# A change to a kernel

A Trainium2 kernel in Tile for eight cores. Each change is traced through the code before it is run; then its result is given, and at the end why.

## The inputs

From the reference program:

~~~python
D_MODEL = 1024
BATCH = 1
SEQ = 512
DEPTH = 2
N_MIXERS = 4
EXPAND = 2
D_INNER = EXPAND * D_MODEL
NORM_EPS = 1e-6
ROPE_THETA = 10000.0
Q_BLOCK = 128
A_HEADS = 16
A_HEAD_DIM = D_INNER // A_HEADS
A_IDX_HEADS = 16
A_IDX_DIM = 64
A_TOPK_MAX = 256
A_SPLITS = (A_HEADS * A_HEAD_DIM, A_HEAD_DIM, A_HEAD_DIM, A_IDX_HEADS * A_IDX_DIM, A_IDX_DIM, A_IDX_HEADS, D_INNER)
B_HEADS = 16
B_HEAD_DIM = D_INNER // B_HEADS
B_CONFIGS = ((128, 1), (512, 4), (2048, 16))
C_HEADS = 8
C_QK_DIM = D_MODEL // C_HEADS
C_V_DIM = D_INNER // C_HEADS
C_CHUNK = 128
C_SPLITS = (C_HEADS * C_QK_DIM, C_HEADS * C_QK_DIM, D_INNER, D_INNER)
D_HEADS = 16
D_K_DIM = D_INNER // D_HEADS
D_V_DIM = D_INNER // D_HEADS
D_CHUNK = 64
kernel_name = "hybrid_dsa_dilated_retnet_hgrn2_trunk"
_drawn_inputs = setup_float32
def setup_float32(seed: int = 0) -> dict:
    key = jax.random.key(0)
    ks = jax.random.split(key, 13)
    a_cols = sum(A_SPLITS)
    c_cols = sum(C_SPLITS)
    na, nb_, nc, nd = (_n_layers_of(m) for m in range(N_MIXERS))
    def w(k, shape, fan_in):
        return jax.random.normal(k, shape, jnp.float32) * (fan_in ** -0.5)
    return {
        "x": jax.random.normal(ks[0], (BATCH, SEQ, D_MODEL), jnp.float32),
        "norm_g": 1.0 + 0.02 * jax.random.normal(ks[1], (DEPTH, D_MODEL), jnp.float32),
        "final_g": 1.0 + 0.02 * jax.random.normal(ks[2], (D_MODEL,), jnp.float32),
        "a_w_in": w(ks[3], (na, D_MODEL, a_cols), D_MODEL),
        "a_w_out": w(ks[4], (na, D_INNER, D_MODEL), D_INNER),
        "b_w_in": w(ks[5], (nb_, D_MODEL, 4 * D_INNER), D_MODEL),
        "b_w_out": w(ks[6], (nb_, D_INNER, D_MODEL), D_INNER),
        "c_w_in": w(ks[7], (nc, D_MODEL, c_cols), D_MODEL),
        "c_w_out": w(ks[8], (nc, D_INNER, D_MODEL), D_INNER),
        "d_w_in": w(ks[9], (nd, D_MODEL, 4 * D_INNER), D_MODEL),
        "d_w_out": w(ks[10], (nd, D_INNER, D_MODEL), D_INNER),
        "hgrn_lb_logits": 0.5 * jax.random.normal(ks[11], (DEPTH, D_INNER), jnp.float32),
    }
def setup_float32(seed=0):
    import zlib
    import numpy as np
    out = dict(_drawn_inputs(seed))
    spreads = {}
    factors = {'norm_g': 4.63, 'final_g': 2.786}
    for name, (base, spread) in spreads.items():
        noise = np.random.default_rng([zlib.crc32(name.encode()), seed]).standard_normal(out[name].shape)
        drawn = base * np.exp(spread * noise) if base else spread * noise
        out[name] = __import__('jax').numpy.asarray(drawn.astype(out[name].dtype))
    for name, factor in factors.items():
        out[name] = (out[name] * factor).astype(out[name].dtype)
    return out
def setup_inputs():
    return {k: jnp.asarray(v).astype(jnp.bfloat16) for k, v in setup_float32(0).items()}
~~~

## The kernel

This version passes the check below. Parts that the changes do not touch are left out, as marked.

~~~python
import numpy as np
import ml_dtypes
import concourse.bass as bass
from concourse import mybir
from concourse.libnrt import ArmIdentity
from concourse.kernels.custom_comms.operand import get_peer_info
F32 = mybir.dt.float32
F16 = mybir.dt.float16
BF = mybir.dt.bfloat16
ALU = mybir.AluOpType
ACT = mybir.ActivationFunctionType
AX = mybir.AxisListType
G = [list(range(8))]
ET = mybir.EngineType
ENG = {ET.PE, ET.Activation, ET.DVE, ET.Pool}
NR = 5
WS = 1024.0
def input_shard_spec():
    return {}
def _tables():
    f = (10000.0 ** (-np.arange(0, 128, 2) / 128.0)).astype(np.float32)
    t = np.arange(512).astype(np.float32)
# ... lines 23 to 54 left out
    for p in range(128):
        j = p % 32
        iqrot[p, 0] = ci[tn, j]
        iqrot[p, 1] = si[tn, j] if p < 64 else -si[tn, j]
    rot1 = np.zeros((128, 2, 512), np.float16)
    for p in range(128):
        rot1[p, 0] = c[tk, p % 64]
        rot1[p, 1] = s[tk, p % 64]
    b1 = np.zeros((128, 512), np.float16)
    tau = tk[:128]
    for blk in range(4):
        d = 128 * (3 - blk) + tau[:, None] - tau[None, :]
        m = (d >= 0) * ((d <= 128).astype(int) + (d % 4 == 0) + (d % 16 == 0))
        v = np.where(m > 0, np.log(np.maximum(m, 1)), -60000.0)
        b1[:, blk * 128:(blk + 1) * 128] = -v
    misc = np.zeros((128, 776), np.float32)
    for b in range(4):
        for r in range(8):
            for il in range(16):
                p = r * 16 + il
                misc[16 * b + il, b * 128 + p] = 1.0
                misc[p, 512 + b * 64 + 16 * b + il] = 1.0
                misc[p, 768 + r] = 1.0
    bf = ml_dtypes.bfloat16
    return dict(own=own, qrot=qrot, cm=cm.astype(bf), iqrot=iqrot, rot1=rot1, b1=b1, misc=misc.astype(bf), ident=np.eye(128).astype(bf))
def kernel(tc, ins, outs):
    nc = tc.nc
    V, S, P, T, Q = nc.vector, nc.scalar, nc.gpsimd, nc.tensor, nc.sync
    tb = {k: nc.inline_tensor(v, name="tb_" + k) for k, v in _tables().items()}
    x = ins["x"][0]
    aw = ins["a_w_in"][0].rearrange("(k p) c -> p k c", p=128)
    awo = ins["a_w_out"][0].rearrange("(h p) c -> p h c", p=128)
    bw = ins["b_w_in"][0].rearrange("(k p) (g c) -> p k g c", p=128, g=4)
    bwo = ins["b_w_out"][0].rearrange("(h p) c -> p h c", p=128)
    out = outs[0][0]
    with tc.sbuf_pool(name="sb", bufs=1) as sb, tc.sbuf_pool(name="wk", bufs=2) as wk, \
            tc.psum_pool(name="ps", bufs=6) as ps, tc.psum_pool(name="pacc", bufs=2) as pacc:
        def bank(shape=(128, 512), dt=F32, name="p"):
            return ps.tile(list(shape), dt, tag="p", name=name)
        def abank(shape=(128, 512), dt=F32, name="o"):
            return pacc.tile(list(shape), dt, tag="o", name=name)
        share = {"fa0": "xin", "fa1": "xin1x", "wikf": "sz1x", "q1": "wq", "q2": "wz", "sz1": "zz", "th": "iqrot", "hgd0": "sqj", "hgd1": "wiqf",
                 "sz": "xT", "Sr": "iqd", "Sl": "qst", "hgF": "iqb", "h2s": "hs", "Sm": "iqa", "below": "iqb", "r1": "sz1x", "rz": "iqr", "fo": "xo",
                 "cs": "qd", "vT1": "qst", "v1": "zd", "htok": "wq", "h2": "zz", "qh10": "kall", "pTa": "xin1", "pTb": "wkv",
                 "m0": "wik", "m1": "wikh", "m2": "wikl", "xg": "xoh", "e00": "xoh", "e01": "iqh", "e10": "iql", "e11": "vall",
                 "qh00": "W2", "qh11": "kc", "oz10": "mb", "oz11": "cm",
                 "self_": "wiq", "qsw": "iqr", "iqp": "wiqh", "qr": "wiql", "oz": "wiq", "b1": "zst"}
        def st(shape, dt, name):
            return sb.tile(list(shape), dt, name=name, tag=share.get(name, name))
        def gate(tile_ap, dep_ap):
            P.tensor_copy(tile_ap, dep_ap)
        idb = st([128, 128], BF, "idb")
        gl = st([16, 128], BF, "gl")
        xo = st([64, 1024], BF, "xo")
        own = st([64, 244], F32, "own")
        xin = st([128, 4, 1024], BF, "xin")
        wkv = st([128, 8, 256], BF, "wkv")
        wik = st([128, 8, 80], BF, "wik")
        wiq = st([128, 8, 128], BF, "wiq")
        iqrot = st([128, 2, 512], F32, "iqrot")
        qrot = st([128, 2, 64], F32, "qrot")
        misc = st([128, 776], BF, "misc")
        cm = st([64, 512], BF, "cm")
        wq = st([128, 8, 256], BF, "wq")
        wz = st([128, 8, 256], BF, "wz")
        xr = x.rearrange("(a p) d -> p a d", p=128)
        Q.dma_start(out=idb[:], in_=tb["ident"][:, :])
        Q.dma_start(out=gl[:], in_=ins["norm_g"][:, :].rearrange("l (k p) -> (l k) p", p=128))
        Q.dma_start(out=xin[:, :, 0:512], in_=xr[:, :, 0:512])
        pid = Q.partition_id()
        Q.dma_start(out=wiq[:], in_=aw[:, :, bass.ds(pid * 128 + 2304, 128)])
        Q.dma_start(out=xo[:], in_=x.rearrange("(i c) d -> c i d", c=8)[bass.ds(pid, 1), :, :].rearrange("c i d -> (c i) d"))
        Q.dma_start(out=wik[:], in_=aw[:, :, 3328:3408])
        Q.dma_start(out=xin[:, :, 512:1024], in_=xr[:, :, 512:1024])
        Q.dma_start(out=wkv[:], in_=aw[:, :, 2048:2304])
        Q.dma_start(out=own[:], in_=tb["own"][bass.ds(pid, 1), :, :].rearrange("c i d -> (c i) d"))
        Q.dma_start(out=wq[:], in_=aw[:, :, bass.ds(pid * 256, 256)])
        Q.dma_start(out=iqrot[:], in_=tb["iqrot"][:, :, :])
        Q.dma_start(out=misc[:], in_=tb["misc"][:, :])
        Q.dma_start(out=qrot[:], in_=tb["qrot"][bass.ds(pid, 1), :, :, :].rearrange("c p a i -> (c p) a i"))
        Q.dma_start(out=wz[:], in_=aw[:, :, bass.ds(pid * 256 + 3408, 256)])
        Q.dma_start(out=cm[:], in_=tb["cm"][bass.ds(pid, 1), :, :].rearrange("c i d -> (c i) d"))
        id16 = st([128, 128], F16, "id16")
        idf = st([64, 64], F32, "idf")
        onesb = st([128, 128], BF, "onesb")
        ones16 = st([128, 128], F16, "ones16")
# ... lines 141 to 143 left out
        def warm(n):
            pw = bank()
            for _ in range(n):
                T.matmul(pw[:], ones16[:], wrm[:], start=True, stop=True)
        sq = st([64, 1024], F32, "sqj")
        ssq = st([64, 1], F32, "ssq")
# ... lines 150 to 163 left out
        with tc.manual_schedule(engines=ENG | {ET.SP}):
# ... lines 165 to 170 left out
            warm(2)
            pg = bank([128, 16], BF)
            T.transpose(pg[:], gl[:], idb[0:16, 0:16])
            def xpose(k):
                px = bank([128, 512], BF)
                for a in range(4):
                    T.transpose(px[:, a * 128:(a + 1) * 128], xin[:, a, k * 128:(k + 1) * 128], idb[:])
                S.copy(xT[:, k, :, :], px[:].rearrange("p (i c) -> p c i", c=8))
            for k in range(4):
                xpose(k)
# ... lines 181 to 183 left out
            P.tensor_copy(wikh[:], wikf[:])
            pxo = bank([128, 8, 64], BF)
            for k in range(8):
                T.transpose(pxo[:, k, :], xo[:, k * 128:(k + 1) * 128], idb[0:64, 0:64])
            warm(5)
            S.copy(xoT[:], pxo[:])
            S.activation(sq[:], xo[:], ACT.Square, accum_out=ssq[:])
            for t in range(2):
                V.tensor_tensor(wiqf[:].rearrange("p k (t h j) -> p k t h j", t=2, h=2)[:, :, t, :, :],
                                wiq[:].rearrange("p k (h t j) -> p k t h j", h=2, t=2)[:, :, t, :, :],
                                gs[:].unsqueeze(2).unsqueeze(3).to_broadcast([128, 8, 2, 32]), ALU.mult)
            for e in (slice(0, 4), slice(4, 8)):
                V.tensor_copy(wiqh[:, e, :], wiqf[:, e, :])
                V.tensor_tensor(wiql[:, e, :], wiqf[:, e, :], wiqh[:, e, :], ALU.subtract)
            for k in range(4, 8):
                xpose(k)
            V.tensor_scalar(ms[:], ssq[:], 1.0 / 1024, 1e-6, ALU.mult, ALU.add)
            P.tensor_tensor(rst[:], ms[:], mhalf[0:64, :], ALU.pow)
            V.tensor_tensor(wikl[:], wikf[:], wikh[:], ALU.subtract)
            V.tensor_tensor(xoh[:], xoT[:], gf[:, 0, :].unsqueeze(2).to_broadcast([128, 8, 64]), ALU.mult)
            piq = abank()
            def iqmm(k):
                for j, w_ in enumerate((wiqh, wiql)):
                    T.matmul(piq[:], w_[:, k, :], xT[:, k, :, :], start=(k == 0 and j == 0), stop=(k == 7 and j == 1))
            for k in range(4):
                iqmm(k)
            pk2 = bank([64, 80])
            n = 0
            for k in range(8):
# ... lines 213 to 216 left out
            S.mul(iwr[:], pk2[:, 64:80], 1.0 / WS)
            pk = bank([64, 256])
            for k in range(8):
                T.matmul(pk[:], xoh[:, k, :], wkv[:, k, :], start=(k == 0), stop=(k == 7))
            for k in range(4, 8):
                iqmm(k)
# ... lines 223 to 227 left out
            def rope_tok(dst, src, cos, sin, d, nm):
                ta = st([64, 2 * d], F32, nm + "a")
                tb_ = st([64, 2 * d], F32, nm + "b")
                cb = cos.unsqueeze(1).to_broadcast([64, 2, d])
                V.tensor_tensor(ta[:].rearrange("p (t j) -> p t j", t=2), src.rearrange("p (t j) -> p t j", t=2), cb, ALU.mult)
                V.tensor_tensor(tb_[:, 0:d], src[:, d:2 * d], sin, ALU.mult)
                V.tensor_tensor(tb_[:, d:2 * d], src[:, 0:d], sin, ALU.mult)
                V.tensor_tensor(dst[:, 0:d], ta[:, 0:d], tb_[:, 0:d], ALU.subtract)
                V.tensor_tensor(dst[:, d:2 * d], ta[:, d:2 * d], tb_[:, d:2 * d], ALU.add)
            ikr = st([64, 64], F32, "ikr")
            rope_tok(ikr, pk2[:, 0:64], ro[:, 128:160], ro[:, 160:192], 32, "ri")
# ... lines 239 to 245 left out
            for k in range(6):
                S.activation(wg[:, 0, k, :], wq[:, k, :], ACT.Copy, scale=gf[:, 0, k:k + 1])
            pkt = bank([128, 3, 64], F16)
            for a in range(3):
                T.transpose(pkt[:, a, :], kst[:, a, :], id16[0:64, 0:64])
            kT = st([128, 3, 64], F16, "kT")
            S.copy(kT[:], pkt[:])
            for k in range(6, 8):
                S.activation(wg[:, 0, k, :], wq[:, k, :], ACT.Copy, scale=gf[:, 0, k:k + 1])
            kall = st([128, 8, 3, 64], F16, "kall")
            vall = st([128, 4, 128], F16, "vall")
            iqd = st([128, 2, 8, 64], F16, "iqd")
            ex1 = tc.collective(replica_groups=G, shared_outs=[kall[:], vall[:], iqd[:]], sems=3, stream="e1")
            cc = ex1.__enter__()
            if True:
                n1 = cc.remote_dma_broadcast_einops(kall[:], kT[:], remote_sem=cc.sems[0], repeat="R p a i -> S p R a i")
                n2 = cc.remote_dma_broadcast_einops(vall[:], vst[:], remote_sem=cc.sems[1], repeat="R (k i) f -> S (R i) k f", sizes=dict(k=4, i=16))
            for k in range(0, 2, 2):
                P.tensor_tensor(wg[:, 1, k:k + 2, :], wz[:, k:k + 2, :], gf[:, 0, k:k + 2].unsqueeze(2).to_broadcast([128, 2, 256]), ALU.mult)
            prr = bank([128, 64])
            T.matmul(prr[:], rst[:].to_broadcast([64, 128]), idf[:], start=True, stop=True)
            piw = bank([128, 4, 16])
            for b in range(4):
                T.matmul(piw[:, b, :], self_[:, b, :], iwr[:], start=True, stop=True)
            rrow = st([128, 64], F32, "rrow")
            ta = st([128, 512], F32, "iqa")
            tb2 = st([128, 512], F32, "iqb")
            iqr = st([128, 512], F32, "iqr")
            iqh = st([128, 8, 64], F16, "iqh")
            iql = st([128, 8, 64], F16, "iql")
            V.tensor_tensor(ta[:], piq[:], iqrot[:, 0, :], ALU.mult)
            V.tensor_tensor(tb2[0:64, :], piq[64:128, :], iqrot[64:128, 1, :], ALU.mult)
            V.tensor_tensor(tb2[64:128, :], piq[0:64, :], iqrot[0:64, 1, :], ALU.mult)
            V.tensor_tensor(iqr[:], ta[:], tb2[:], ALU.add)
            S.copy(iqh[:].rearrange("p c i -> p (c i)"), iqr[:])
            S.copy(rrow[:], prr[:])
            def do_iql():
                V.tensor_tensor(iql[:].rearrange("p c i -> p (c i)"), iqr[:], iqh[:].rearrange("p c i -> p (c i)"), ALU.subtract)
            iwm = st([128, 4, 2, 8], F32, "iwm")
            V.tensor_tensor(iwm[:], piw[:].rearrange("p b (r g) -> p b g r", g=2),
                            misc[:, 768:776].unsqueeze(1).unsqueeze(1).to_broadcast([128, 4, 2, 8]), ALU.mult)
            iwp = st([128, 4, 2], F32, "iwp")
            V.tensor_reduce(iwp[:], iwm[:], AX.X, ALU.add)
            iwh = st([128, 4, 2], F16, "iwh")
            V.tensor_copy(iwh[:], iwp[:])
# ... lines 291 to 295 left out
            for hl, src in ((0, iqh), (1, iql)):
# ... lines 297 to 300 left out
                for t in range(2):
                    tot += cc.remote_dma_broadcast_einops(
                        iqd[hl * 64 + t * 32:hl * 64 + t * 32 + 32, :, :, :], src[t * 64:t * 64 + 64, :, :],
                        remote_sem=cc.sems[2], rearrange="R (h j) S i -> S j h R i", sizes=dict(h=2, j=32))
            cc.wait_inc(cc.sems[0], n1, acquire=[kall[:]])
            cc.wait_inc(cc.sems[1], n2, acquire=[vall[:]])
            cc.wait_inc(cc.sems[2], tot, acquire=[iqd[:]])
            ex1.__exit__(None, None, None)
            qrs = st([128, 2, 64], F32, "qrs")
# ... lines 310 to 314 left out
            def proj(w_, dst, h, late=False):
                pq = bank([128, 512])
                for k in range(8):
                    T.matmul(pq[:], wg[:, w_, k, h * 128:(h + 1) * 128], xT[:, k, :, :], start=(k == 0), stop=(k == 7))
                ev = lambda: S.copy(dst[:, h, :, :].rearrange("p c i -> p (c i)"), pq[:])
                if late:
                    return ev
                ev()
            def a2a(dst, recv, nm):
                with tc.collective(replica_groups=G, shared_outs=[recv[:]], sems=1, stream=nm) as cc:
                    n1 = cc.remote_dma_broadcast_einops(recv[:], dst[:], remote_sem=cc.sems[0], rearrange="R p h S i -> S p R h i")
                    cc.wait_inc(cc.sems[0], n1, acquire=[recv[:]])
            proj(0, qst, 0)
            proj(0, qst, 1)
            a2a(qst, qd, "e2q")
            mb = st([128, 512], BF, "mb")
            P.memset(mb[64:128, :], 0.0)
            def kslot(tile, a, nb, lo=0, hi=128):
                return tile[lo:hi, :, a, :].rearrange("p r (k i) -> p k r i", k=4)[:, 0:nb, :, :]
            iqp = st([128, 2, 4, 8, 16], F16, "iqp")
# ... lines 335 to 344 left out
            def score(b, g):
                N = 128 * (b + 1)
                pr = bank([128, 512])
                T.matmul(pr[:, 0:N], iqp[:, g, b, :, :], kslot(kall, 1, b + 1), start=True, stop=False)
                T.matmul(pr[:, 0:N], iqp[:, g, b, :, :], kslot(kall, 2, b + 1), start=False, stop=True)
                rh = wk.tile([128, 512], F16, tag="rh", name="rh", bufs=3)
                S.activation(rh[:, 0:N], pr[:, 0:N], ACT.Relu)
                rl = wk.tile([128, 512], F16, tag="rl", name="rl", bufs=3)
                V.scalar_tensor_tensor(rl[:, 0:N], pr[:, 0:N], 0.0, rh[:, 0:N], ALU.max, ALU.subtract)
                rel[(b, g)] = (rh, rl)
            def ssum(n, b, g):
                N = 128 * (b + 1)
                rh, rl = rel[(b, g)]
                for e, r_ in enumerate((rh, rl)):
                    T.matmul(pscf[:, 0:N], W2[:, 2 * b + g, :, :], r_[:, 0:N], start=(n == 0 and e == 0), stop=(n == 7 and e == 1))
# ... lines 360 to 374 left out
            wo0 = [sb.tile([128, 4, 1024], BF, name="wo0", tag="wo%d" % j) for j in range(4)]
# ... lines 376 to 380 left out
            def load_wo0(js):
                for j, e in js:
                    Q.dma_start(out=wo0[j][:, e * 2:e * 2 + 2, :], in_=awo[:, j * 4 + e * 2:j * 4 + e * 2 + 2, :])
# ... lines 384 to 417 left out
            for r in range(NR):
# ... lines 419 to 428 left out
                V.scalar_tensor_tensor(thrs[:, r + 1, :], own[:, 226 + 3 * r:229 + 3 * r], lev[:, r:r + 1], td[:, r, :] if r else own[:, 211:214], ALU.mult, ALU.add)
            gate(wo0[2][0:1, 0, 0:1], zd[0:1, 0, 0, 0:1])
            load_wo0(wos[4:])
            for k in range(0, 8, 2):
                for e in range(2):
                    Q.dma_start(out=wl1[:, k + e, :, :], in_=bw[:, k + e, :, bass.ds(pid * 256, 256)])
            Q.dma_start(out=rot1[:], in_=tb["rot1"][:, :, :])
            Q.dma_start(out=b1[:], in_=tb["b1"][:, :])
            for e in range(2):
                Q.dma_start(out=gF[64 * e:64 * e + 64, :], in_=ins["final_g"][512 * e:512 * e + 512].unsqueeze(0).to_broadcast([64, 512]))
            zz = st([128, 16, 64], F32, "zz")
            P.tensor_tensor(zz[:], zd[:].rearrange("p r h i -> p (r h) i"), rrow[:].unsqueeze(1).to_broadcast([128, 16, 64]), ALU.mult)
            up = st([64, 1], F32, "up")
            V.tensor_scalar(up[:], thrs[:, NR, 0:1], 3.0 * 4.0 ** -(NR + 1), None, ALU.add)
            S.activation(junk2[:], Sn[:], ACT.Sign, bias=up[:], scale=-1.0, accum_out=cnt[:, NR, 0:1])
            below = st([64, 512], F32, "below")
            V.scalar_tensor_tensor(below[:], Sn[:], up[:], Sm[:], ALU.is_lt, ALU.mult)
# ... lines 446 to 453 left out
            th = st([128, 16, 64], F32, "th")
            S.activation(th[:], zz[:], ACT.Tanh, scale=0.5)
            sz = st([128, 16, 64], F32, "sz")
            P.tensor_tensor(sz[:], zz[:], th[:], ALU.mult)
            P.tensor_tensor(sz[:], sz[:], zz[:], ALU.add)
            idF = st([128, 128], F32, "idF")
            P.tensor_copy(idF[:], idb[:])
            oz = st([128, 16, 64], F16, "oz")
            pSs, pms, dns, dgs, pes, po0 = {}, {}, {}, {}, {}, {}
            def rows0(b):
                N = 128 * (b + 1)
                for g in range(2):
                    pS = bank([128, 512])
                    T.matmul(pS[:, 0:N], qr[:, b, g, :, :], kc[:, 0:b + 1, :], start=True, stop=False)
                    T.matmul(pS[:, 0:N], selb[:, b, g, :], mb[:, 0:N], start=False, stop=True)
                    pSs[(b, g)] = pS
            def soft0(b, mid=None):
                N = 128 * (b + 1)
                pms[b] = wk.tile([128, 2, 512], F16, tag="pm", name="pm", bufs=3)
                dns[b] = wk.tile([128, 2], F32, tag="dn", name="dn", bufs=4)
                for g in range(2):
                    mx = wk.tile([128, 1], F32, tag="mx0", name="mx0", bufs=8)
                    V.tensor_reduce(mx[:], pSs[(b, g)][:, 0:N], AX.X, ALU.max, negate=True)
                    S.activation(pms[b][:, g, 0:N], pSs[(b, g)][:, 0:N], ACT.Exp, bias=mx[:], accum_out=dns[b][:, g:g + 1])
                if mid:
                    mid()
            def diag0(b):
                rd = wk.tile([128, 2], F32, tag="rd", name="rd", bufs=2)
                V.reciprocal(rd[:], dns[b][:])
                dgs[b] = wk.tile([128, 2, 128], F16, tag="dgr", name="dgr", bufs=2)
                for g in range(2):
                    V.tensor_scalar(dgs[b][:, g, :], id16[:], rd[:, g:g + 1], None, ALU.mult)
            lates = []
            def late0():
                while lates:
                    lates.pop(0)()
            def tr0(b, engs, evs="SV"):
                pe = wk.tile([128, 4, 256], F16, tag="pe", name="pe", bufs=3)
                for n, k0 in enumerate(range(0, b + 1, 2)):
                    nk = min(2, b + 1 - k0)
                    pt = bank([128, 2, 256])
                    for k in range(k0, k0 + nk):
                        for g in range(2):
                            T.matmul(pt[:, k - k0, g * 128:(g + 1) * 128], pms[b][:, g, k * 128:(k + 1) * 128], dgs[b][:, g, :], start=True, stop=True)
                    eng = S.copy if engs[n] == "S" else V.tensor_copy
                    def ev(eng=eng, o=pe[:, k0:k0 + nk, :], i=pt[:, 0:nk, :]):
                        eng(o, i)
                    if engs[n] in evs:
                        ev()
                    else:
                        lates.append(ev)
                pes[b] = pe
            def pv0(b):
                j = b // 2
                if b % 2:
                    po0[j] = abank([128, 2, 256])
                for k in range(b + 1):
                    T.matmul(po0[j][:, b % 2, :], vall[:, k, :], pes[b][:, k, :], start=(k == 0), stop=(k == b))
            def v4(ap):
                return ap.rearrange("p b (h i) -> p b h i", i=16)
            def fin0(j):
                V.tensor_tensor(oz[:, :, 32 * j:32 * j + 32].rearrange("p h (b i) -> p b h i", b=2), v4(po0[j][:]), sz[:, :, 32 * j:32 * j + 32].rearrange("p h (b i) -> p b h i", b=2), ALU.mult)
# ... lines 516 to 543 left out
            r1 = st([128, 8, 64], F16, "r1")
            ex3 = tc.collective(replica_groups=G, shared_outs=[hgd[0][:], hgd[1][:], r1[:]], sems=5, stream="e3")
            cc = ex3.__enter__()
            for p in range(4):
                py = bank([128, 2, 64])
                two = slice(2 * p, 2 * p + 2)
                for k in range(2):
                    d = p * 2 + k
                    for h in range(16):
                        T.matmul(py[:, k, :], wo0[h // 4][:, h % 4, d * 128:(d + 1) * 128], oz[:, h, :], start=(h == 0), stop=(h == 15))
                for k in range(2):
                    d = p * 2 + k
                    V.scalar_tensor_tensor(hg[p][:, k, :], py[:, k, :], gf[:, 1, d:d + 1], xg[:, d, :], ALU.mult, ALU.add)
                V.tensor_tensor(hT[:, two, :], py[:], xoT[:, two, :], ALU.add)
                S.activation(hs[:, two, :], hT[:, two, :], ACT.Square)
                n1 = cc.remote_dma_broadcast_einops(hgd[p // 2][:, p % 2, :, :, :], hg[p][:], remote_sem=cc.sems[p], repeat="R p k i -> S p R k i")
            def hm(k):
                return hgd[k // 4][:, (k // 2) % 2, :, k % 2, :].rearrange("p r (k i) -> p k r i", k=4)
            pqk = {(g, 0): bank() for g in range(2)}
            def r1x(ks, h, g):
                for k in ks:
                    T.matmul(pqk[(g, h)][:], wl1[:, k, g, h * 128:(h + 1) * 128], hm(k), start=(k == 0), stop=(k == 7))
            def got(p):
                cc.wait_inc(cc.sems[p], n1, acquire=[hgd[p // 2][:, p % 2, :, :, :]])
            got(0)
            for g in range(2):
                r1x((0, 1), 0, g)
            pss = bank([64, 1])
            for k in range(8):
                T.matmul(pss[:], hs[:, k, :], onesb[:, 0:1], start=(k == 0), stop=(k == 7))
            m_ = st([64, 1], F32, "n1m")
            V.tensor_scalar(m_[:], pss[:], 1.0 / 1024, 1e-6, ALU.mult, ALU.add)
            r_ = st([64, 1], F32, "n1r")
            P.tensor_tensor(r_[:], m_[:], mhalf[0:64, :], ALU.pow)
            got(1)
            for g in range(2):
                r1x((2, 3), 0, g)
            pr_ = bank([128, 64])
            T.matmul(pr_[:], r_[:].to_broadcast([64, 128]), idf[:], start=True, stop=True)
            r1o = st([128, 64], F16, "n1rr")
            V.tensor_copy(r1o[:], pr_[:])
            n2 = cc.remote_dma_broadcast_einops(r1[:], r1o[:], remote_sem=cc.sems[4], repeat="R p i -> S p R i")
            for p in (2, 3):
                got(p)
                for g in range(2):
                    r1x((2 * p, 2 * p + 1), 0, g)
            cc.wait_inc(cc.sems[4], n2, acquire=[r1[:]])
            ex3.__exit__(None, None, None)
            wo1 = [sb.tile([128, 4, 1024], BF, name="wo1", tag="wo%d" % j) for j in range(4)]
            gate(wo1[0][0:1, 0, 0:1], r1[0:1, 0, 0:1])
            for j in range(4):
                for e in range(2):
                    Q.dma_start(out=wo1[j][:, e * 2:e * 2 + 2, :], in_=bwo[:, j * 4 + e * 2:j * 4 + e * 2 + 2, :])
            r1k = r1[:].rearrange("p r (k i) -> p k r i", k=4)
            cs = st([128, 2, 512], F16, "cs")
            for a in range(2):
                V.tensor_tensor(cs[:, a, :].rearrange("p (k r i) -> p k r i", k=4, r=8), rot1[:, a, :].rearrange("p (k r i) -> p k r i", k=4, r=8), r1k, ALU.mult)
            rz16 = st([128, 512], F16, "rz16")
            P.tensor_copy(rz16[:].rearrange("p (k r i) -> p k r i", k=4, r=8), r1k)
            qkh = {}
            def rope1(g, h, W=V):
                m = [st([128, 512], F16, "m%d" % (2 * g + j)) for j in range(2)]
                o_ = st([128, 512], F16, "qh%d%d" % (g, h))
                e = es[(g, h)]
                W.tensor_tensor(m[0][:], e[:], cs[:, 0, :], ALU.mult)
                W.tensor_tensor(m[1][:], e[:], cs[:, 1, :], ALU.mult)
                V.tensor_tensor(o_[0:64, :], m[0][0:64, :], m[1][64:128, :], ALU.subtract)
                V.tensor_tensor(o_[64:128, :], m[0][64:128, :], m[1][0:64, :], ALU.add)
                qkh[(g, h)] = o_
            es = {}
            def evac(g, h):
                e = st([128, 512], F16, "e%d%d" % (g, h))
                S.activation(e[:], pqk[(g, h)][:], ACT.Copy, scale=(-128.0 ** -0.5 if g == 0 else 1.0))
                es[(g, h)] = e
            evac(0, 0)
            evac(1, 0)
            pqk[(0, 1)] = bank()
            r1x(range(8), 1, 0)
            evac(0, 1)
            rt = st([128, 4], F32, "rt")
            v1 = st([128, 4, 256], F16, "v1")
            vT1 = st([128, 2, 512], F16, "vT1")
            pS1, pm1, dn1, dg1, po1 = {}, {}, {}, {}, {}
            oz1 = [st([128, 8, 64], F16, "oz1%d" % h) for h in range(2)]
            od = [st([128, 8, 64], F16, "od%d" % h) for h in range(2)]
            sz1 = st([128, 2, 512], F32, "sz1")
            pT1 = [st([128, 4, 512], F16, "pT" + "ab"[h]) for h in range(2)]
            def rows1(h):
                for b in (3, 2, 1, 0):
                    N = 128 * (b + 1)
                    pS = bank([128, 512])
                    T.matmul(pS[:, 0:N], qkh[(0, h)][:, b * 128:(b + 1) * 128], qkh[(1, h)][:, 0:N], start=True, stop=True)
                    pS1[(h, b)] = pS
            def soft1(h):
                dn1[h] = wk.tile([128, 4], F32, tag="dn1", name="dn1")
                for b in (3, 2, 1, 0):
                    N = 128 * (b + 1)
                    mx = wk.tile([128, 1], F32, tag="mx", name="mx", bufs=8)
                    jk = wk.tile([128, 512], F32, tag="pm", name="jk", bufs=3)
                    V.tensor_tensor_reduce(jk[:, 0:N], pS1[(h, b)][:, 0:N], b1[:, (3 - b) * 128:512], 1.0, 3e38, ALU.add, ALU.min, mx[:])
                    pm1[(h, b)] = wk.tile([128, 512], F16, tag=("rh", "rl")[b % 2], name="pm1", bufs=3)
                    S.activation(pm1[(h, b)][:, 0:N], jk[:, 0:N], ACT.Exp, scale=-1.0, bias=mx[:], accum_out=dn1[h][:, b:b + 1])
            def diag1(h, bs):
                lo_, n = min(bs), len(bs)
                rd = wk.tile([128, 4], F32, tag="rd1", name="rd1", bufs=4)
                V.reciprocal(rd[:, 0:n], dn1[h][:, lo_:lo_ + n])
                for b in bs:
                    dg1[(h, b)] = wk.tile([128, 128], F16, tag="dgr1", name="dgr1", bufs=8)
                    V.tensor_scalar(dg1[(h, b)][:], id16[:], rd[:, b - lo_:b - lo_ + 1], None, ALU.mult)
            def tr1(h, bs, eng):
                for b in bs:
                    pt = bank([128, 4, 128])
                    for k in range(b + 1):
                        T.matmul(pt[:, k, :], pm1[(h, b)][:, k * 128:(k + 1) * 128], dg1[(h, b)][:], start=True, stop=True)
                    (S.copy if eng[3 - b] == "S" else V.tensor_copy)(pT1[h][:, 0:b + 1, b * 128:(b + 1) * 128], pt[:, 0:b + 1, :])
            def vproj(h):
                pv = abank([128, 512])
                for k in range(8):
                    T.matmul(pv[:], wl1[:, k, 2, h * 128:(h + 1) * 128], hm(k), start=(k == 0), stop=(k == 7))
                S.copy(vT1[:, h, :], pv[:])
            def vtr(h):
                pv = bank([128, 4, 128], F16)
                for k2 in range(4):
                    T.transpose(pv[:, k2, :], vT1[:, h, k2 * 128:(k2 + 1) * 128], id16[:])
                for k2 in range(4):
                    S.activation(v1[:, k2, h * 128:(h + 1) * 128], pv[:, k2, :], ACT.Copy, scale=rt[:, k2:k2 + 1])
            zp = {}
            def zmm(h):
                zp[h] = bank([128, 512])
                for k in range(8):
                    T.matmul(zp[h][:], wl1[:, k, 3, h * 128:(h + 1) * 128], hm(k), start=(k == 0), stop=(k == 7))
            def zsilu(h):
                z1 = wk.tile([128, 512], F32, tag="pe", name="z1", bufs=3)
                V.tensor_tensor(z1[:], zp[h][:], rz16[:], ALU.mult)
                t1 = wk.tile([128, 512], F32, tag="t1", name="t1")
                S.activation(t1[:], z1[:], ACT.Tanh, scale=0.5)
                P.tensor_tensor(t1[:], t1[:], z1[:], ALU.mult)
                P.tensor_tensor(sz1[:, h, :], t1[:], z1[:], ALU.add)
            def pv1(h, bs):
                if h not in po1:
                    po1[h] = abank()
                for b in bs:
                    for k in range(b + 1):
                        T.matmul(po1[h][:, b * 128:(b + 1) * 128], v1[:, k, h * 128:(h + 1) * 128], pT1[h][:, k, b * 128:(b + 1) * 128], start=(k == 0), stop=(k == b))
            def fin1(h):
                V.tensor_tensor(oz1[h][:].rearrange("p c (k i) -> p k c i", k=4), po1[h][:].rearrange("p (k c i) -> p k c i", k=4, c=8),
                                sz1[:, h, :].rearrange("p (k c i) -> p k c i", k=4, c=8), ALU.mult)
                return cc4.remote_dma_broadcast_einops(od[h][:], oz1[h][:], remote_sem=cc4.sems[h], rearrange="R p S i -> S p R i")
            h2 = st([128, 4, 2, 64], F32, "h2")
            h2s = st([128, 4, 2, 64], BF, "h2s")
            fo = st([128, 512], BF, "fo")
            hv = hT[:].rearrange("p (h k) i -> p k h i", h=2)
            def wout1(h, a):
                py = bank([128, 2, 2, 64])
                for k in range(2):
                    for e in range(2):
                        d = e * 4 + 2 * a + k
                        for r in range(8):
                            T.matmul(py[:, k, e, :], wo1[r // 2][:, 2 * (r % 2) + h, d * 128:(d + 1) * 128], od[h][:, r, :], start=(r == 0), stop=(r == 7))
                V.tensor_tensor((hv if h == 0 else h2)[:, 2 * a:2 * a + 2, :, :], py[:], hv[:, 2 * a:2 * a + 2, :, :], ALU.add)
            ex4 = tc.collective(replica_groups=G, shared_outs=[od[0][:], od[1][:]], sems=2, stream="e4")
            cc4 = ex4.__enter__()
            rope1(0, 0)
            rope1(1, 0)
            prt = bank([128, 4])
            for k in range(4):
                T.matmul(prt[:, k:k + 1], rz16[:, k * 128:(k + 1) * 128], c16[:], start=True, stop=True)
            S.copy(rt[:], prt[:])
            pqk[(1, 1)] = bank()
            r1x(range(8), 1, 1)
            evac(1, 1)
            rows1(0)
            rope1(0, 1, P)
            soft1(0)
            zmm(0)
            vproj(0)
            rope1(1, 1)
            zsilu(0)
            rows1(1)
            diag1(0, (3, 2, 1, 0))
            soft1(1)
            tr1(0, (3, 2, 1, 0), "VVVV")
            zmm(1)
            vtr(0)
            zsilu(1)
            vproj(1)
            pv1(0, (3, 2, 1, 0))
            diag1(1, (3, 2, 1, 0))
            n1 = fin1(0)
            vtr(1)
            tr1(1, (3, 2, 1, 0), "SVSV")
            pv1(1, (3, 2, 1, 0))
            cc4.wait_inc(cc4.sems[0], n1, acquire=[od[0][:]])
            n2 = fin1(1)
            for a in range(2):
                wout1(0, a)
            cc4.wait_inc(cc4.sems[1], n2, acquire=[od[1][:]])
            ex4.__exit__(None, None, None)
            fa = st([128, 8, 512], BF, "fa0")
            ex5 = tc.collective(replica_groups=G, shared_outs=[fa[:]], sems=4, stream="e5")
            cc = ex5.__enter__()
            pth = [abank([128, 256]) for a in range(2)]
            ps2 = bank([128, 1])
            hgF = st([128, 512], F32, "hgF")
            def trn(a):
                for k in range(2 * a, 2 * a + 2):
                    T.transpose(pth[a][:, (k - 2 * a) * 128:(k - 2 * a + 1) * 128], h2[:, k, :, :].rearrange("p h i -> p (h i)"), idF[:])
            def ssum(a):
                for k in range(2 * a, 2 * a + 2):
                    for e in range(2):
                        for o in range(2):
                            T.matmul(ps2[64 * o:64 * o + 64, :], h2s[:, k, e, :], onesb[:, 0:1], start=(k == 0 and e == 0), stop=(k == 3 and e == 1))
            def sq2(a):
                S.activation(h2s[:, 2 * a:2 * a + 2, :, :], h2[:, 2 * a:2 * a + 2, :, :], ACT.Square)
            def gmul(a):
                V.tensor_tensor(hgF[:, a * 256:a * 256 + 256], pth[a][:], gF[:, a * 256:a * 256 + 256], ALU.mult)
            wout1(1, 0)
            sq2(0)
            wout1(1, 1)
            sq2(1)
            ssum(0)
            trn(0)
            gmul(0)
            trn(1)
            gmul(1)
            ssum(1)
            mf = st([128, 1], F32, "mf")
            V.tensor_scalar(mf[:], ps2[:], 1.0 / 1024, 1e-6, ALU.mult, ALU.add)
            r2 = st([128, 1], F32, "r2")
            P.tensor_tensor(r2[:], mf[:], mhalf[:], ALU.pow)
            V.tensor_scalar(fo[:, 0:256], hgF[:, 0:256], r2[:], None, ALU.mult)
            S.activation(fo[:, 256:512], hgF[:, 256:512], ACT.Copy, scale=r2[:])
        pas = {a.logical: a.pa for a in (ArmIdentity(k, n=128) for k in range(128))}
        for arm in tc.SwitchCoreId([ET.Pool, ET.SP], n=128):
            rank = arm.logical % 8
            home = arm.logical - rank
            peer = [get_peer_info(pas[home + r], pas[home]) for r in range(8)]
            me = peer[rank]
            if rank:
                for j in range(2):
                    for e in range(2):
                        cc.remote_dma(fa[64 * e:64 * e + 64, rank, j * 256:j * 256 + 256], fo[64 * e:64 * e + 64, j * 256:j * 256 + 256], remote_sem=cc.sems[2 * j + e],
                                      pid=me.peer_pid, routing_id=me.peer_routing_id, dma_engine_mask=me.peer_dma_mask)
                continue
# ... lines 788 to 792 left out
            for j in range(2):
                for e in range(2):
                    got = fa[64 * e:64 * e + 64, :, j * 256:j * 256 + 256]
                    cc.wait_inc(cc.sems[2 * j + e], total, acquire=[got])
                    Q.dma_start(out=rows[:, 1:8, e * 512 + j * 256:e * 512 + j * 256 + 256], in_=got[:, 1:8, :])
        ex5.__exit__(None, None, None)
~~~

## The check

Each version is built for the chip and then run in the instruction-level simulator with its race detector on. The run must end, and the outputs must be finite and agree with the reference within bounds. A version can fail by a data race, a semaphore race, a deadlock, NaN or inf, wrong values, a read of memory that it has not written, or a refusal by the build. The simulator fills memory that was never written with NaN and refuses most reads of bytes that still belong to an earlier tile. Tile gives a tile its slot at its first write; tiles of one tag take their slots in the order in which the code first writes them, while other ready work may be reordered; a deadlock over slots is found when the kernel is built. The race detector takes semaphore waits and drains, with what follows from them, as order. Queue order serves between TensorE's matmuls and transposes, except in the row-tile case below; on another engine it does not order a compute instruction's write after an earlier compute instruction's read, whatever the distance. It also counts as data races, when nothing orders them, two engines on one PSUM bank and 32-partition quadrant, reads included; two matmuls from different row tiles of one tiling mode into one bank and quadrant; and two Pool instructions in which different Q7 cores both read or both write the same 16 partitions, the cores being counted from each operand's start partition. A wait on an engine's compute instruction covers its earlier compute instructions. Most reads of SBUF or PSUM bytes last written under another tensor's name are refused, padding included.

## Change 1, to the kernel above

~~~diff
--- before.py
+++ after.py
@@ -95,7 +95,7 @@
             return pacc.tile(list(shape), dt, tag="o", name=name)
         share = {"fa0": "xin", "fa1": "xin1x", "wikf": "sz1x", "q1": "wq", "q2": "wz", "sz1": "zz", "th": "iqrot", "hgd0": "sqj", "hgd1": "wiqf",
                  "sz": "xT", "Sr": "iqd", "Sl": "qst", "hgF": "iqb", "h2s": "hs", "Sm": "iqa", "below": "iqb", "r1": "sz1x", "rz": "iqr", "fo": "xo",
-                 "cs": "qd", "vT1": "qst", "v1": "zd", "htok": "wq", "h2": "zz", "qh10": "kall", "pTa": "xin1", "pTb": "wkv",
+                 "cs": "qd", "vT1": "qst", "v1": "zd", "htok": "wq", "h2": "zz", "zh": "iqa", "th1": "sz1x", "poz": "iqr", "qh10": "kall", "pTa": "xin1", "pTb": "wkv",
                  "m0": "wik", "m1": "wikh", "m2": "wikl", "xg": "xoh", "e00": "xoh", "e01": "iqh", "e10": "iql", "e11": "vall",
                  "qh00": "W2", "qh11": "kc", "oz10": "mb", "oz11": "cm",
                  "self_": "wiq", "qsw": "iqr", "iqp": "wiqh", "qr": "wiql", "oz": "wiq", "b1": "zst"}
@@ -634,9 +634,10 @@
                     pS = bank([128, 512])
                     T.matmul(pS[:, 0:N], qkh[(0, h)][:, b * 128:(b + 1) * 128], qkh[(1, h)][:, 0:N], start=True, stop=True)
                     pS1[(h, b)] = pS
-            def soft1(h):
-                dn1[h] = wk.tile([128, 4], F32, tag="dn1", name="dn1")
-                for b in (3, 2, 1, 0):
+            def soft1(h, bs):
+                if h not in dn1:
+                    dn1[h] = wk.tile([128, 4], F32, tag="dn1", name="dn1")
+                for b in bs:
                     N = 128 * (b + 1)
                     mx = wk.tile([128, 1], F32, tag="mx", name="mx", bufs=8)
                     jk = wk.tile([128, 512], F32, tag="pm", name="jk", bufs=3)
@@ -650,23 +651,35 @@
                 for b in bs:
                     dg1[(h, b)] = wk.tile([128, 128], F16, tag="dgr1", name="dgr1", bufs=8)
                     V.tensor_scalar(dg1[(h, b)][:], id16[:], rd[:, b - lo_:b - lo_ + 1], None, ALU.mult)
-            def tr1(h, bs, eng):
-                for b in bs:
-                    pt = bank([128, 4, 128])
+            pt1 = {}
+            def trm(h):
+                for b in (3, 2, 1, 0):
+                    pt1[(h, b)] = bank([128, 4, 128])
                     for k in range(b + 1):
-                        T.matmul(pt[:, k, :], pm1[(h, b)][:, k * 128:(k + 1) * 128], dg1[(h, b)][:], start=True, stop=True)
-                    (S.copy if eng[3 - b] == "S" else V.tensor_copy)(pT1[h][:, 0:b + 1, b * 128:(b + 1) * 128], pt[:, 0:b + 1, :])
-            def vproj(h):
-                pv = abank([128, 512])
-                for k in range(8):
-                    T.matmul(pv[:], wl1[:, k, 2, h * 128:(h + 1) * 128], hm(k), start=(k == 0), stop=(k == 7))
-                S.copy(vT1[:, h, :], pv[:])
+                        T.matmul(pt1[(h, b)][:, k, :], pm1[(h, b)][:, k * 128:(k + 1) * 128], dg1[(h, b)][:], start=True, stop=True)
+            def tre(h, eng):
+                for b in (3, 2, 1, 0):
+                    (S.copy if eng[3 - b] == "S" else V.tensor_copy)(pT1[h][:, 0:b + 1, b * 128:(b + 1) * 128], pt1[(h, b)][:, 0:b + 1, :])
+            pvs = {}
+            def vproj(h, ks):
+                if h not in pvs:
+                    pvs[h] = abank([128, 512])
+                for k in ks:
+                    T.matmul(pvs[h][:], wl1[:, k, 2, h * 128:(h + 1) * 128], hm(k), start=(k == 0), stop=(k == 7))
+                if ks[-1] == 7:
+                    if h:
+                        V.tensor_tensor(vT1[:, h, :], pvs[h][:], rz16[:], ALU.mult)
+                    else:
+                        S.copy(vT1[:, h, :], pvs[h][:])
             def vtr(h):
                 pv = bank([128, 4, 128], F16)
                 for k2 in range(4):
                     T.transpose(pv[:, k2, :], vT1[:, h, k2 * 128:(k2 + 1) * 128], id16[:])
+                if h:
+                    S.mul(v1[:, :, 128:256], pv[:], 0.5)
+                    return
                 for k2 in range(4):
-                    S.activation(v1[:, k2, h * 128:(h + 1) * 128], pv[:, k2, :], ACT.Copy, scale=rt[:, k2:k2 + 1])
+                    S.activation(v1[:, k2, 0:128], pv[:, k2, :], ACT.Copy, scale=rt[:, k2:k2 + 1])
             zp = {}
             def zmm(h):
                 zp[h] = bank([128, 512])
@@ -679,6 +692,28 @@
                 S.activation(t1[:], z1[:], ACT.Tanh, scale=0.5)
                 P.tensor_tensor(t1[:], t1[:], z1[:], ALU.mult)
                 P.tensor_tensor(sz1[:, h, :], t1[:], z1[:], ALU.add)
+            zh = st([128, 512], F32, "zh")
+            th1 = st([128, 512], F32, "th1")
+            poz = st([128, 512], F32, "poz")
+            pzh = []
+            def zhalf(a):
+                pz = bank([128, 256])
+                pzh.append(pz)
+                for k in range(8):
+                    T.matmul(pz[:], wl1[:, k, 3, 128:256], hm(k)[:, 2 * a:2 * a + 2, :, :], start=(k == 0), stop=(k == 7))
+            def zf1(a):
+                sl = slice(a * 256, a * 256 + 256)
+                V.tensor_tensor(zh[:, sl], pzh[a][:], rz16[:, sl], ALU.mult)
+                S.activation(th1[:, sl], zh[:, sl], ACT.Tanh, scale=0.5)
+            def zf2(a):
+                sl = slice(a * 256, a * 256 + 256)
+                V.tensor_tensor(poz[:, sl], po1[1][:, sl], zh[:, sl], ALU.mult)
+                for k in range(2 * a, 2 * a + 2):
+                    sk = slice(k * 128, k * 128 + 128)
+                    V.scalar_tensor_tensor(oz1[1][:, :, 16 * k:16 * k + 16], th1[:, sk].rearrange("p (c i) -> p c i", c=8),
+                                           1.0, poz[:, sk].rearrange("p (c i) -> p c i", c=8), ALU.add, ALU.mult)
+            def send1(h):
+                return cc4.remote_dma_broadcast_einops(od[h][:], oz1[h][:], remote_sem=cc4.sems[h], rearrange="R p S i -> S p R i")
             def pv1(h, bs):
                 if h not in po1:
                     po1[h] = abank()
@@ -688,7 +723,7 @@
             def fin1(h):
                 V.tensor_tensor(oz1[h][:].rearrange("p c (k i) -> p k c i", k=4), po1[h][:].rearrange("p (k c i) -> p k c i", k=4, c=8),
                                 sz1[:, h, :].rearrange("p (k c i) -> p k c i", k=4, c=8), ALU.mult)
-                return cc4.remote_dma_broadcast_einops(od[h][:], oz1[h][:], remote_sem=cc4.sems[h], rearrange="R p S i -> S p R i")
+                return send1(h)
             h2 = st([128, 4, 2, 64], F32, "h2")
             h2s = st([128, 4, 2, 64], BF, "h2s")
             fo = st([128, 512], BF, "fo")
@@ -713,28 +748,36 @@
             r1x(range(8), 1, 1)
             evac(1, 1)
             rows1(0)
-            rope1(0, 1, P)
-            soft1(0)
+            rope1(0, 1)
+            soft1(0, (3, 2, 1, 0))
             zmm(0)
-            vproj(0)
+            vproj(0, range(0, 3))
             rope1(1, 1)
-            zsilu(0)
             rows1(1)
             diag1(0, (3, 2, 1, 0))
-            soft1(1)
-            tr1(0, (3, 2, 1, 0), "VVVV")
-            zmm(1)
+            zsilu(0)
+            trm(0)
+            soft1(1, (3, 2))
+            vproj(0, range(3, 8))
+            soft1(1, (1, 0))
+            tre(0, "VSVS")
+            zhalf(0)
             vtr(0)
-            zsilu(1)
-            vproj(1)
+            diag1(1, (3, 2, 1, 0))
+            zf1(0)
+            vproj(1, range(8))
             pv1(0, (3, 2, 1, 0))
-            diag1(1, (3, 2, 1, 0))
             n1 = fin1(0)
+            trm(1)
+            tre(1, "VSVS")
             vtr(1)
-            tr1(1, (3, 2, 1, 0), "SVSV")
+            zhalf(1)
             pv1(1, (3, 2, 1, 0))
+            zf1(1)
+            zf2(0)
+            zf2(1)
             cc4.wait_inc(cc4.sems[0], n1, acquire=[od[0][:]])
-            n2 = fin1(1)
+            n2 = send1(1)
             for a in range(2):
                 wout1(0, a)
             cc4.wait_inc(cc4.sems[1], n2, acquire=[od[1][:]])
~~~

### Trace

**Step 1, the hunks.**
- `share`: `zh`→`iqa`, `th1`→`sz1x`, `poz`→`iqr`.
- `soft1(h, bs)`: split into calls; `dn1[h]` made once.
- `tr1` becomes `trm` (four "p" banks, PE) and `tre` (copies to `pT1`).
- `vproj(h, ks)`: split group in one "o" bank; for h=1 the evacuation is on V and multiplies by `rz16`.
- `vtr`: for h=1, one `S.mul(..., 0.5)`.
- `zhalf`, `zf1`, `zf2`, `send1`: the gate of head 1 in halves, replacing `zmm(1)`, `zsilu(1)`, `fin1(1)`.
- Call order: `rope1(0, 1)` moves from Pool to V; the rest is reordered.

**Step 2, the shared slots.** Does a new tile overlap something live, or outgrow its slot?
- `zh` is 512 F32 = 2048 bytes; `ta` in `iqa` has that size. `Sm` is last read in the printed lines by the `below` instruction, long before.
- `poz` is 2048 bytes in `iqr`, the size of the tile `iqr`. `qsw`, which shares it, belongs to layer 0; its lines are left out.
- `th1` is 2048 bytes in `sz1x`. `wikf` has the shape of `wikh`/`wikl`, 8·80, presumably F32, though its declaration is left out. `r1` is 1024 bytes, read last by the gate, `cs` and `rz16`, and `cc.wait_inc(cc.sems[4], n2, acquire=[r1[:]])` has taken every peer's write before that. No late remote write can land in `th1`.

First writes follow those tiles in code order. Each half of `zh` and `th1` is written by `zf1(a)` before `zf2(a)` reads it, under the same name.

**Step 3, the "p" banks (6), PE in order.** Can PE wait for a bank that only a later PE result frees?
- `rows1(0)` takes 4 and `zmm(0)` a fifth.
- `rows1(1)` takes the sixth, then three banks freed by V's `soft1(0)`. Its operands come from `rope1(0,1)` and `rope1(1,1)` on V, which need only the evacuations.
- Live now: `zp[0]` and four `pS1[(1,b)]`. `trm(0)`: b=3 takes the free bank; b=2 takes that of `zp[0]`, freed by V's `z1` multiply; b=1 and b=0 need those of `pS1[(1,3)]` and `pS1[(1,2)]`.

Those two are freed by `soft1(1, (3, 2))`, written after `trm(0)`. Is this a cycle? The V reductions need `pS1` from `rows1(1)`, earlier on PE, plus `jk` and `mx` slots. They need nothing from `trm(0)`. PE waits while V goes on, so no cycle exists; ready work on other engines is not tied to PE's place in the text.

**Step 4, the `rh`/`rl` slots.** With three per tag, `rl` serves (0,3), (0,1), (1,3), (1,1), and the fourth needs `pm1[(0,3)]` released, which `trm(0)` does. Does `trm(0)` need exp(1,1)? S order is: exps of h=0, Tanh of `zsilu(0)`, exp(1,3), exp(1,2), the `vT1` copy, exp(1,1), exp(1,0). The copy needs `vproj(0, range(3, 8))`, after `trm(0)` on PE; of `soft1(1)`, `trm(0)` needs only V's reductions of (1,3) and (1,2). `rh` goes the same way with (0,2) for (1,0). For `jk`, three slots: V's (1,3) reuses the slot of exp(0,2), and (1,0) reuses that of exp(1,3), which precedes the `vT1` copy on S. Every edge leads back to earlier work.

**Step 5, remaining banks.**
- `zhalf(0)` and `vtr(0)` take the banks of `pS1[(1,1)]` and `pS1[(1,0)]`, freed by V's reductions.
- `trm(1)` takes the four freed by `tre(0)`, two by V and two by S. `diag1(1)` precedes on V and needs the h=1 exps.
- `vtr(1)` and `zhalf(1)` take those of `pv` of `vtr(0)` and `pzh[0]`, freed by S and by `zf1(0)`.

V's order is `tre(0)`, `diag1(1)`, `zf1(0)`, the `vT1` multiply, `fin1(0)`, `tre(1)`, `zf1(1)`, `zf2`. `fin1(0)` needs `pv1(0)`, which stands before `trm(1)` on PE and needs `tre(0)` and S's `v1` writes, so it closes too.

**Step 6, the "o" banks (2).** First writes: `pvs[0]`, `pvs[1]`, `po1[0]`, `po1[1]`. `po1[0]` takes the bank freed by `S.copy(vT1[:, 0])`; `po1[1]` that freed by the V multiply or by `fin1(0)`. Later `pth` takes those freed by `fin1(0)` and `zf2`. The split `vproj(0)` has start only at k=0 and stop at k=7; between them PE writes other banks, so the zero-region rule of the Trainium skill's PSUM page (a first matmul clears bits over its own 2 KiB bank) does not reach it.

**Step 7, bank conflicts.** Does V share a bank with S? Each `pt1` bank has one reader by `"VSVS"`; `pzh[a]` and `po1[1]` are read by V only, `pv` by S only. Two halves of z are two tiles; where half 1 takes the bank of half 0, PE's first write waits until V has read half 0.

**Step 8, the values of head 1.** Formerly `v1` was scaled by `rt`, and the gate is z(1+tanh(z/2)) = 2·silu(z). `c16` is not printed. `fin1`, `wout1`, the probabilities and raw `wo1` contain no other half, so `rt` must hold r/2. The new `rz16` multiply and `0.5` give the same factor. `rz16` columns are (k r i), as are those of `hm(k)`.

**Step 9, indices.** `hm(k)` is [128,4,8,16]; its slice 2a:2a+2 gives 256 columns, a·256 onward. In `zf2`, k runs 0,1 then 2,3; `sk` for k=3 is 384:512, seen as (c i) with c=8, and goes to `oz1[1][:, :, 48:64]`. `fin1` has the same (k c i) → c (k i) map. All 64 columns are written before `send1(1)`.

**Step 10, operand legality.** `zf1`, `zf2` and the `vT1` multiply each have one PSUM input, within the limit of one given on the PSUM page. V and S read PSUM as F16 or F32; all outputs are in SBUF. Pool loses `rope1` work and touches no PSUM. `sz1[:, 1, :]` is now unwritten, and `fin1(0)` reads only `sz1[:, 0, :]`.

**Step 11, the exchange.** Sending head 0 precedes `cc4.wait_inc(cc4.sems[0], n1, ...)`, and `n2 = send1(1)` precedes the second wait; one send per semaphore remains on every core. The acquire lists are as before.

**Step 12, weighing.** No fault is found. The riskiest access is `trm(0)` claiming banks that a later-written `soft1(1, (3, 2))` frees; it closes because `V.tensor_tensor_reduce(jk[...], pS1[(h, b)][...])` depends only on `rows1(1)` and earlier exps. A builder that insists on text order across engines would report a slot deadlock; that is the residual risk. The forecast is a pass.

Verdict before the run: it passes the check (chance of passing: 80 in 100).

### Result

The version passed the check.

## Why change 1 passed

A near version was refused by the build:

~~~text
AssertionError: scalar_tensor_tensor: out lowers to [[512, 128], [16, 2], [64, 8], [1, 16]], which has 3 free dimensions of more than one element; the compiler back end takes at most two besides the partition dimension (contiguous dimensions merge: slice or rearrange the operand so that they do, or issue one scalar_tensor_tensor per outer index) (the compiler back end: "ScalarTensorTensor instruction requires 2D or 3D inputs")
~~~

From that version to this one (the hunks that bear on the fault; 4 others are left out):

~~~diff
--- before.py
+++ after.py
@@ -698,11 +702,15 @@
                 for k in range(8):
                     T.matmul(pz[:], wl1[:, k, 3, 128:256], hm(k)[:, 2 * a:2 * a + 2, :, :], start=(k == 0), stop=(k == 7))
-            def zfin(a):
+            def zf1(a):
                 sl = slice(a * 256, a * 256 + 256)
                 V.tensor_tensor(zh[:, sl], pzh[a][:], rz16[:, sl], ALU.mult)
                 S.activation(th1[:, sl], zh[:, sl], ACT.Tanh, scale=0.5)
+            def zf2(a):
+                sl = slice(a * 256, a * 256 + 256)
                 V.tensor_tensor(poz[:, sl], po1[1][:, sl], zh[:, sl], ALU.mult)
-                V.scalar_tensor_tensor(oz1[1][:, :, 32 * a:32 * a + 32].rearrange("p c (k i) -> p k c i", k=2), th1[:, sl].rearrange("p (k c i) -> p k c i", k=2, c=8),
-                                       1.0, poz[:, sl].rearrange("p (k c i) -> p k c i", k=2, c=8), ALU.add, ALU.mult)
+                for k in range(2 * a, 2 * a + 2):
+                    sk = slice(k * 128, k * 128 + 128)
+                    V.scalar_tensor_tensor(oz1[1][:, :, 16 * k:16 * k + 16], th1[:, sk].rearrange("p (c i) -> p c i", c=8),
+                                           1.0, poz[:, sk].rearrange("p (c i) -> p c i", c=8), ALU.add, ALU.mult)
             def send1(h):
                 return cc4.remote_dma_broadcast_einops(od[h][:], oz1[h][:], remote_sem=cc4.sems[h], rearrange="R p S i -> S p R i")
~~~

The place where this rewrite could most easily have broken is the shape of the gated output in `zf2`. The near version issued one `V.scalar_tensor_tensor` per half, writing `oz1[1][:, :, 32 * a:32 * a + 32].rearrange("p c (k i) -> p k c i", k=2)`. The message prints what that lowers to: after the partition pair, `[16, 2], [64, 8], [1, 16]`. No two of these merge, so there are three free dimensions, where the message allows two for this instruction. The rule comes from the message.

The line that keeps this version right is `for k in range(2 * a, 2 * a + 2):`. With k fixed, `oz1[1][:, :, 16 * k:16 * k + 16]` has only `[64, 8]` and `[1, 16]`. The inputs, `th1[:, sk]` and `poz[:, sk]` seen as (c i), are contiguous runs of 128 elements. Over both calls k is 0 to 3, so all 64 columns of every c are written before `send1(1)`.

`fin1` writes a (k c i) output too, but through `tensor_tensor`, which passes in the kernel; the message speaks of `scalar_tensor_tensor`. The half-wise multiplies by `rz16` and by `zh` write contiguous 256-column slices. Data reach the `scalar_tensor_tensor` of `zf2` through `th1` and `poz`, both written earlier under those names.

On a chip. No chip run of this version is shown, and a pass in the simulator leaves that open.

The trace in hindsight. The forecast was right. Step 9 came nearest to the deciding point: it ran k through 0,1 then 2,3 and followed the (c i) view to `oz1[1][:, :, 48:64]`, but for indices only. Step 10, on operand legality, checked PSUM inputs and dtypes and did not count free dimensions, so the limit that refused the near version went untested. Steps 3 to 6, recounted, hold: six "p" banks and two "o" banks close without a cycle, and the build found no slot deadlock, which settles the doubt in step 12. Step 8 guessed that `rt` holds r/2, since `c16` is left out; the agreement with the reference supports it. Step 2 guessed the F32 type of `wikf`.

To carry over. When a `scalar_tensor_tensor` is given a rearranged operand, lower each operand to its step and count pairs, merge the contiguous ones, and check that at most two free dimensions remain; otherwise issue one instruction per outer index.
